# A change to a kernel

A Trainium2 kernel in raw Bass. Each change is traced through the code before it is run; then its result is given, and at the end why.

## The inputs

From the reference program:

~~~python
D_MODEL = 1024
BATCH = 1
SEQ = 256
DEPTH = 2
CHUNK = 64
N_A = DEPTH // 2
N_B = DEPTH - N_A
N_DENSE = (DEPTH + 1) // 2
N_MOE = DEPTH // 2
CONV_WIDTH = 31
HEAD_DIM = 64
N_HEADS = D_MODEL // HEAD_DIM
N_KV_HEADS = 4
GROUP = N_HEADS // N_KV_HEADS
WINDOW_CHUNKS = 2
NUM_BUCKETS = 32
MAX_DISTANCE = 128
D_FF = 2816
N_EXPERTS = 8
TOP_K = 2
D_FF_EXPERT = 3584
EPS = 1e-6
kernel_name = "yoco_conformer_swa_sink_moe"
_drawn_inputs = setup_inputs
def setup_inputs(seed: int = 0) -> dict:
    key = jax.random.key(seed)
    ks = jax.random.split(key, 32)
    f32 = jnp.float32
    def nrm(k, shape, fan_in):
        return jax.random.normal(k, shape, f32) * (fan_in ** -0.5)
    def gain(k, shape):
        return jnp.ones(shape, f32) + 0.01 * jax.random.normal(k, shape, f32)
    def small(k, shape, scale=0.01):
        return scale * jax.random.normal(k, shape, f32)
    D = D_MODEL
    return {
        "x": jax.random.normal(ks[0], (BATCH, SEQ, D), f32),
        "norm_mix_g": gain(ks[1], (DEPTH, D)),
        "norm_ffn_g": gain(ks[2], (DEPTH, D)),
        "conv_pw1_w": nrm(ks[3], (N_A, D, 2 * D), D),
        "conv_pw1_b": small(ks[4], (N_A, 2 * D)),
        "conv_dw_w": nrm(ks[5], (N_A, CONV_WIDTH, D), CONV_WIDTH),
        "conv_dw_b": small(ks[6], (N_A, D)),
        "conv_ln_g": gain(ks[7], (N_A, D)),
        "conv_ln_b": small(ks[8], (N_A, D)),
        "conv_pw2_w": nrm(ks[9], (N_A, D, D), D),
        "conv_pw2_b": small(ks[10], (N_A, D)),
        "kv_norm_g": gain(ks[11], (D,)),
        "w_k": nrm(ks[12], (D, N_KV_HEADS * HEAD_DIM), D),
        "w_v": nrm(ks[13], (D, N_KV_HEADS * HEAD_DIM), D),
        "w_q": nrm(ks[14], (N_B, D, N_HEADS * HEAD_DIM), D),
        "attn_sinks": small(ks[15], (N_B, N_HEADS), 0.5),
        "w_o": nrm(ks[16], (N_B, N_HEADS * HEAD_DIM, D), N_HEADS * HEAD_DIM),
        "rel_bias": small(ks[17], (NUM_BUCKETS, N_HEADS), 0.5),
        "ffd_w_gate": nrm(ks[18], (N_DENSE, D, D_FF), D),
        "ffd_w_up": nrm(ks[19], (N_DENSE, D, D_FF), D),
        "ffd_w_down": nrm(ks[20], (N_DENSE, D_FF, D), D_FF),
        "moe_router_w": nrm(ks[21], (N_MOE, D, N_EXPERTS), D),
        "moe_router_b": small(ks[22], (N_MOE, N_EXPERTS)),
        "moe_w_gate": nrm(ks[23], (N_MOE, N_EXPERTS, D, D_FF_EXPERT), D),
        "moe_w_up": nrm(ks[24], (N_MOE, N_EXPERTS, D, D_FF_EXPERT), D),
        "moe_w_down": nrm(ks[25], (N_MOE, N_EXPERTS, D_FF_EXPERT, D), D_FF_EXPERT),
        "final_norm_g": gain(ks[26], (D,)),
    }
def setup_inputs(seed=0):
    import zlib
    import numpy as np
    out = dict(_drawn_inputs(seed))
    spreads = {}
    factors = {'kv_norm_g': 8.0,
     'attn_sinks': 64.0,
     'final_norm_g': 31.468,
     'conv_ln_b': 2.895,
     'moe_router_b': 8.0}
    for name, (base, spread) in spreads.items():
        noise = np.random.default_rng([zlib.crc32(name.encode()), seed]).standard_normal(out[name].shape)
        drawn = base * np.exp(spread * noise) if base else spread * noise
        out[name] = __import__('jax').numpy.asarray(drawn.astype(out[name].dtype))
    for name, factor in factors.items():
        out[name] = (out[name] * factor).astype(out[name].dtype)
    return out
~~~

## The kernel

This version passes the check below. Parts that the changes do not touch are left out, as marked.

~~~python
import math
from contextlib import ExitStack
import numpy as np
import concourse.bass as bass
from concourse import mybir
P = 128
S = 256
D = 1024
TT = S // P
DC = D // P
HALF = 512
CONV = 31
# ... lines 13 to 20 left out
E, F_EXP = 8, 3584
EB = F_EXP // HALF
# ... lines 23 to 34 left out
U_MOE = U_O + O_UNITS
PASS_UNITS = 6 * EB
PASS_HALVES = 2 * PASS_UNITS
MAX_PASSES = 11
# ... lines 39 to 46 left out
I32 = mybir.dt.int32
# ... lines 48 to 76 left out
def trunk(nc, x, norm_mix_g, norm_ffn_g, conv_pw1_w, conv_pw1_b, conv_dw_w, conv_dw_b, conv_ln_g,
# ... lines 78 to 81 left out
    with ctx:
        def sb(name, shape, dt=F32):
            return ctx.enter_context(nc.sbuf_tensor(name, shape, dt))
        def sem(name):
            return ctx.enter_context(nc.semaphore(name))
        ring = sb("ring", [P, RING, UNIT])
        wh = sb("wh", [P, SPLITS, HUNIT], F32R)
        wl = sb("wl", [P, SPLITS, HUNIT], F32R)
        both = sb("both", [P, 2 * CHUNK + 2 * DC * S], F32R)
        ath = sb("ath", [P, 4, P], F32R)
        atl = sb("atl", [P, 4, P], F32R)
        hnl = sb("hnl", [P, TT, D], F32R)
        yh = sb("yh", [P, D], F32R)
# ... lines 95 to 101 stand in the diff
        prob = sb("prob", [P, 2, TT, GROUP, BAND])
        bias = sb("bias", [P, 2, TT, GROUP, BAND])
        gB = sb("gB", [P, D])
        rw = sb("rw", [P, DC, E])
        nsinks = sb("nsinks", [P, HEADS])
        X = sb("X", [P, TT, D])
        R1 = sb("R1", [P, 2048])
        R2 = sb("R2", [P, DC * (S + CONV - 1)])
        R3 = sb("R3", [P, 3136])
        ident = sb("ident", [P, P])
        ones = sb("ones", [P, P])
        cv = sb("cv", [P, CV_ROWS])
        sinks = sb("sinks", [P, HEADS])
        rb = sb("rb", [P, E])
        ss = sb("ss", [P, 5, TT])
        ms = sb("ms", [P, 5, TT])
        rstd = sb("rstd", [P, 5, TT])
        mhalf = sb("mhalf", [P, TT])
        eps = sb("eps", [P, 1])
# ... lines 121 to 128 stand in the diff
        upad = R2[:, :].rearrange("p (k s) -> p k s", k=DC)
        sq = R2[:, 0:2048].rearrange("p (k s) -> p k s", k=DC)
        dw = R3[:, 2816:3072].rearrange("p (k w) -> p k w", k=DC)
        rows = R3[:, 0:1024]
        pw2_bias = R3[:, 0:1024]
        cvrows = R3[0:CV_ROWS, 1024:1152]
        sig = R3[:, 1024:1536].rearrange("p (b s) -> p b s", b=2)
        vA = R3[:, 1536:1536 + DVE_CHUNKS * S].rearrange("p (k s) -> p k s", k=DVE_CHUNKS)
# ... lines 137 to 140 left out
        diag = R3[:, 2560:2816].rearrange("p (t c) -> p t c", t=TT)
# ... lines 142 to 148 left out
        fsil = R3[:, 0:1024].rearrange("p (b c) -> p b c", b=2)
        fact = R3[:, 1024:2048].rearrange("p (b j s) -> p b j s", b=2, j=2)
        frest = R2[:, 0:2048].rearrange("p (b a c s) -> p b a c s", b=2, a=2, c=2)
        QT = R2[:, 0:2048].rearrange("p (k s) -> p k s", k=DC)
        KT = R3[:, 0:CHUNK + KV_HEADS * S]
        KTg = KT[:, CHUNK:].rearrange("p (j a s) -> p j a s", j=2, a=2)
        VB = R3[:, 1088:2112].rearrange("p (c d) -> p c d", c=4)
        probT = R1[:, :].rearrange("p (b t h q) -> p b t h q", b=2, t=TT, h=GROUP)
        softm = small[:, 0:192].rearrange("p (g v t h) -> p g v t h", g=KV_HEADS, v=6, t=TT)
        xgh = both[:, 2 * CHUNK + 2 * D:2 * CHUNK + 3 * D].rearrange("p (k s) -> p k s", k=DC)
        xgl = both[:, 2 * CHUNK + 3 * D:2 * CHUNK + 4 * D].rearrange("p (k s) -> p k s", k=DC)
        hn = prob[:, :, :, :, :].rearrange("p b t h k -> p b (t h k)")
# ... lines 161 to 171 stand in the diff
            return col(a).rearrange("p (t e) -> p t e", t=TT)
        logit, best, first, second = by_tile(0), by_tile(16), by_tile(32), by_tile(48)
        bestf, mask, rankm, comb = by_tile(64), by_tile(80), by_tile(96), by_tile(112)
        gap, gexp, g1, g2 = col(128, 2), col(130, 2), col(132, 2), col(134, 2)
        over, cum, wide, extra = col(136, 8), col(144, 8), col(152, 8), col(160, 4)
        tabf = col(200, 36)
        best_i = tab[:, 40:56].bitcast(U32).rearrange("p (t e) -> p t e", t=TT)
# ... lines 179 to 223 left out
        dve = sem("dve_chain")
# ... lines 225 to 243 left out
        hnh_ready = sem("hnh_ready")
        hnl_ready = sem("hnl_ready")
# ... lines 246 to 249 left out
        dgap = sem("gap_ready")
        egap = sem("gap_exp")
        mask_ready = sem("mask_ready")
        rank_done = sem("rank_done")
        table_ready = sem("table_ready")
        slots_ready = sem("slots_ready")
        rows_done = sem("rows_done")
        rows_ready = sem("rows_ready")
# ... lines 258 to 264 stand in the diff
        bias_cut = sem("bias_cut")
        q_high = sem("q_high")
        q_low = sem("q_low")
        q_ready = sem("q_ready")
# ... lines 269 to 277 left out
        place_done = sem("place_done")
        place_ready = sem("place_ready")
# ... lines 280 to 283 left out
        y_high = sem("y_high")
        y_low = sem("y_low")
        o_done = sem("o_done")
        o_added = sem("o_added")
# ... lines 288 to 295 left out
        def product_done(eng, n, later=0):
            if n < U_FFD:
                eng.wait_ge(units_used, n + 1)
            else:
                eng.wait_ge(halves_used, later * PASS_HALVES + half_no(n, 1) + 1)
        dense_at = {u: U_FFD + n for n, u in enumerate(dense_units())}
        expert_at = {u: U_MOE + n for n, u in enumerate(expert_units())}
# ... lines 303 to 324 left out
        def _(sp):
# ... lines 326 to 332 left out
            for t in range(TT):
                sp.dma_start(X[:, t, :], x[0, t * P:(t + 1) * P, :]).then_inc(x_in[t], 16)
# ... lines 335 to 382 left out
            sp.wait_ge(table_ready, 1)
            passes = sp.value_load(tab[0:1, 32:33], min_val=E, max_val=MAX_PASSES)
# ... lines 385 to 390 left out
            for t in range(TT):
                for half in range(2):
                    cols = slice(half * HALF, (half + 1) * HALF)
                    sp.wait_ge(final_ready, 2 * t + half + 1)
                    sp.dma_start(out[0, t * P:(t + 1) * P, cols], X[:, t, cols]).then_inc(stored, 16)
            sp.wait_ge(stored, 16 * 2 * TT)
        @block.gpsimd
        def _(pool):
            pool.memset(ident[:, :], 0.0).then_inc(consts, 1)
            pool.memset(ones[:, :], 1.0 / D).then_inc(consts, 1)
# ... lines 401 to 404 left out
            pool.affine_select(out=ident[:, :], in_=ident[:, :], compare_op=ALU.not_equal, fill=1.0, base=0,
                               pattern=[[-1, P]], channel_multiplier=1).then_inc(consts, 1)
# ... lines 407 to 422 left out
                root(1, t)
            pool.wait_ge(var_done, TT)
            pool.memset(ones[:, :], 1.0).then_inc(consts, 1)
            for t in range(TT):
# ... lines 427 to 432 stand in the diff
                               pattern=[[1, P]], channel_multiplier=-1).then_inc(consts, 1)
            pool.memset(KT[:, 0:CHUNK], 0.0).then_inc(kv_pads, 1)
            pool.memset(VB[0:64, 0, :], 0.0).then_inc(kv_pads, 1)
            pool.wait_ge(bias_out, 16)
            def load_bias(g):
                src = bass.AP(tensor=scratch.tensor, offset=GROUP * g * CHUNK * DELTAS + CHUNK - 1,
# ... lines 439 to 449 left out
            for g in range(KV_HEADS):
                pool.wait_ge(rden_ready, g + 1)
                for t in range(TT):
                    pool.tensor_tensor(prob[:, g % 2, t], prob[:, g % 2, t],
                                       spread(softm[:, g, 5, t, :].rearrange("p (h a) -> p h a", a=1), 2, BAND),
                                       ALU.mult).then_inc(prob_ready, 1)
                if g < 2:
                    pool.wait_ge(biased, 2 * g + 2)
                    load_bias(g + 2)
                    cut_bias(g + 2)
            for t in range(TT):
# ... lines 461 to 466 stand in the diff
        def _(sa):
            vectors = [(CV_MIX0, norm_mix_g.rearrange("l (k p) -> (l k) p", p=P)),
                       (CV_FFN0, norm_ffn_g.rearrange("l (k p) -> (l k) p", p=P)),
                       (CV_KV, kv_norm_g.rearrange("(k p) -> k p", p=P)),
# ... lines 471 to 486 left out
            def norm_out(n, dst, gain):
                for k in (0, 1, 4, 5):
                    sa.wait_ge(xT_done, 4 * n + k // 2 + 1)
                    sa.mul(dst[:, k, :], xT_bank(k), cv[:, gain + k:gain + k + 1]).then_inc(hT_act, 1)
# ... lines 491 to 494 left out
            def make_taps(some):
                for m, (c, w) in some:
                    if m >= DIAGS:
                        sa.wait_ge(tap_used, m - DIAGS + 1)
                    sa.mul(taps[:, m % DIAGS, :], ident[:, :], dw[:, c, w:w + 1]).then_inc(tap_act, 1)
# ... lines 500 to 524 left out
            for t in range(TT):
                for part, (lo, hi) in enumerate(((0, DVE_CHUNKS), (DVE_CHUNKS, DC))):
                    sa.wait_ge(vc_ready, 2 * t + part + 1)
# ... lines 528 to 540 left out
            def high_parts(n, later=0):
                for h in range(2):
# ... lines 543 to 546 left out
                    sa.copy(wh[:, place(n, h), :], ring_half(n, h)).then_inc(wh_ready, 1)
            def norm_high(n, dst, gain):
                for k in range(DC):
                    sa.wait_ge(xT_done, 4 * n + k // 2 + 1)
                    sa.mul(dst[:, k, :], xT_bank(k), cv[:, gain + k:gain + k + 1]).then_inc(h_high, 1)
            def fact_high(i):
# ... lines 553 to 555 left out
                sa.copy(fact_parts(i)[0], fact[:, i % 2]).then_inc(facth_ready, 1)
# ... lines 557 to 560 left out
            for i in range(FB):
# ... lines 562 to 564 left out
                for c in range(2):
                    sa.copy(frest[:, i % 2, 0, c, :], PB[4 + c][:, S:]).then_inc(frest_ready, 1)
# ... lines 567 to 570 left out
                for c in range(2):
                    sa.copy(frest[:, i % 2, 1, c, :], PB[6 + c][:, S:]).then_inc(frest_ready, 1)
# ... lines 573 to 582 left out
            for k in range(DC):
                if k % 2 == 0:
                    sa.wait_ge(h_low, DC + k + 2)
                sa.mul(qh[:, k, :], xT_bank(k), cv[:, CV_MIX1 + k:CV_MIX1 + k + 1]).then_inc(q_high, 1)
# ... lines 587 to 592 left out
            sa.copy(VB[:, 1:4:2, :], PB[1][:, :].rearrange("p (c d) -> p c d", c=2)).then_inc(v_evicted, 1)
            high_parts(U_Q + 1)
            def queries(g):
                product_done(sa, U_Q + g)
                sa.mul(QT[:, 2 * g:2 * g + 2, :], q_bank(g)[:, :], HD ** -0.5).then_inc(q_ready, 1)
# ... lines 598 to 605 left out
            def probs_T(g):
                for t in range(TT):
                    sa.wait_ge(pT_done, TT * g + t + 1)
                    sa.copy(probT[:, g % 2, t], PB[own_bank(g) + t][:, :]).then_inc(pT_act, 1)
# ... lines 610 to 628 left out
            def router_in_T(t):
                sa.wait_ge(hrT_done, t + 1)
                sa.copy(tokens(hrT[:, 0:4, :], t), PB[4 + 2 * t][:, :].rearrange("p (k s) -> p k s", k=4))\
                    .then_inc(hrT_act, 1)
            def token_high(t):
                sa.wait_ge(hn_ready, t + 1)
                sa.wait_ge(rstd_ready, 3 * TT + t + 1)
                sa.mul(hnh[:, t, :], hn[:, t, :], rstd[:, 3, t:t + 1]).then_inc(hnh_ready, 1)
            norm_square(3, 0, R1)
            router_in_T(0)
            norm_square(3, 1, R1)
            router_in_T(1)
            token_high(0)
            high_parts(expert_at["g", 0, 1])
# ... lines 643 to 651 stand in the diff
                    sa.wait_ge(gathered, 2 * i + q + 1)
                    sa.copy(xgh[:, 4 * q:4 * q + 4, :], PB[5 + q][:, :].rearrange("p (k s) -> p k s", k=4))\
                        .then_inc(xgh_ready, 1)
            def split_high(i, kind, b):
                for part in range(2):
                    high_parts(expert_at[kind, b, part], i)
            def silu(i, b):
                product_done(sa, expert_at["g", b, 1], i)
                sa.activation(act, PB[0][:, :], ACT.Silu).then_inc(sil_ready, 1)
            def act_high(i, b):
# ... lines 662 to 697 stand in the diff
            with sa.Fori(0, final) as i:
                expert_pass(i, False)
            with sa.Fori(final, passes) as i:
                expert_pass(i, True)
            for t in range(TT):
                sa.wait_ge(x_final, t + 1)
                sa.activation(R1[:, t * D:(t + 1) * D], X[:, t, :], ACT.Square,
                              accum_out=ss[:, 4, t:t + 1]).then_inc(squares, 1)
        @block.tensor
        def _(pe):
            used = [0]
            def consume(ins):
                used[0] += 1
                ins.then_inc(units_used, 1)
# ... lines 712 to 717 left out
            pe.transpose(PB[0][:, 0:CV_ROWS], cvrows, ident[0:CV_ROWS, 0:CV_ROWS]).then_inc(cv_T, 1)
# ... lines 719 to 950 left out
            for t in range(TT):
                pe.wait_ge(hrT_act, t + 1)
                pe.wait_ge(hrT_dve, t + 1)
                for k in range(DC):
                    mm = pe.matmul(PB[t][:, 0:E], hrT[:, k, t * P:(t + 1) * P], rw[:, k, :],
# ... lines 956 to 959 left out
            pe.wait_ge(consts, 10)
            pe.matmul(PB[2][:, 0:E], tri, mask[:, 0, :], start=True, stop=True)
            pe.matmul(PB[2][:, E:2 * E], tri, mask[:, 1, :], start=True, stop=False)
            pe.matmul(PB[2][:, E:2 * E], ones[:, :], mask[:, 0, :], start=False, stop=True).then_inc(rank_done, 1)
# ... lines 964 to 971 stand in the diff
                            mm = pe.matmul(PB[5 + half][:, :], pick[:, t, :],
# ... lines 973 to 981 stand in the diff
                    mm.then_inc(gathered, 1)
            def expert_in(i, kind, b):
                bank = PB[0 if kind == "g" else 1]
                if b:
                    pe.wait_ge(sil_ready if kind == "g" else act_ready, i * EB + b)
                for part in range(2):
                    n = expert_at[kind, b, part]
                    if kind == "g" and b == 0:
                        pe.wait_ge(xgl_ready, 2 * i + (part + 1))
                    for h in range(2):
                        split_done(pe, n, h, i)
                        for q in range(2):
                            k = 4 * part + 2 * h + q
# ... lines 995 to 997 left out
            def expert_out(i, b, parts_of=range(2)):
                pe.wait_ge(atl_ready, i * EB + (b + 1))
                for part in parts_of:
                    n = expert_at["d", b, part]
                    for h in range(2):
                        split_done(pe, n, h, i)
                        j = 2 * part + h
                        for half in range(2):
                            mm = three_passes(PB[3 + half][:, :], (ath[:, j, :], atl[:, j, :]),
                                              parts(n, h, slice(half * HALF, (half + 1) * HALF)),
                                              b == 0 and j == 0, b == EB - 1 and j == 3)
                        mm.then_inc(halves_used, 1)
            def transpose_act(i, b):
                pe.wait_ge(act_ready, i * EB + (b + 1))
# ... lines 1012 to 1058 stand in the diff
            with pe.Fori(0, final) as i:
                expert_pass(i, False)
            with pe.Fori(final, passes) as i:
                expert_pass(i, True)
            assert used[0] == U_FFD
        @block.vector
        def _(ve):
            chain = [0]
            def link(ins):
                chain[0] += 1
                ins.then_inc(dve, 1)
                ve.wait_ge(dve, chain[0])
# ... lines 1071 to 1085 left out
            def add_mix(n, t):
# ... lines 1087 to 1090 left out
                for half in range(2):
                    xs = X[:, t, half * HALF:(half + 1) * HALF]
                    ve.tensor_tensor(xs, x_bank(t, half)[:, :], xs, ALU.add).then_inc(x_upd, 1)
# ... lines 1094 to 1109 left out
            for t in range(TT):
                ve.tensor_tensor(X[:, t, :], X[:, t, :], pw2_bias, ALU.add).then_inc(x_biased, 1)
            ve.wait_ge(cv_ready, 2)
            def glu(c):
                ve.wait_ge(sig_ready, c + 1)
                ve.scalar_tensor_tensor(out=upad[:, c, CONV - 1:], in0=PB[c // 2 % 2][:, (c % 2) * S:(c % 2 + 1) * S],
                                        scalar=cv[:, CV_PW1B + c:CV_PW1B + c + 1], in1=sig[:, c % 2, :],
                                        op0=ALU.add, op1=ALU.mult).then_inc(glu_ready, 1)
            def conv_tap(c, w):
                v = v_chunk(c)
                if w == 0:
                    ins = ve.tensor_scalar(v, upad[:, c, 0:S], dw[:, c, 0:1], cv[:, CV_DWB + c:CV_DWB + c + 1],
                                           ALU.mult, ALU.add)
                else:
                    ins = ve.scalar_tensor_tensor(out=v, in0=upad[:, c, w:w + S], scalar=dw[:, c, w:w + 1], in1=v,
# ... lines 1125 to 1131 left out
            for m, (c, w) in enumerate(vector_taps()):
# ... lines 1133 to 1140 left out
                ins = conv_tap(c, w)
                if w == CONV - 1:
                    ins.then_inc(v_dve, 1)
                else:
                    ins.then_inc(dve, 1)
# ... lines 1146 to 1163 left out
            def low_parts(n, later=0):
                for h in range(2):
                    ve.wait_ge(wh_ready, later * PASS_HALVES + (half_no(n, h) + 1))
                    ve.tensor_tensor(wl[:, place(n, h), :], ring_half(n, h), wh[:, place(n, h), :].bitcast(F32),
                                     ALU.subtract).then_inc(wl_ready, 1)
            norm_parts = [0]
            def norm_low(high_part, low_part, gain):
                for k in range(DC):
# ... lines 1172 to 1174 left out
                    ve.scalar_tensor_tensor(out=low_part[:, k, :], in0=xT_bank(k), scalar=cv[:, gain + k:gain + k + 1],
                                            in1=high_part[:, k, :].bitcast(F32), op0=ALU.mult,
                                            op1=ALU.subtract).then_inc(h_low, 1)
            ve.wait_ge(router_in, 32)
            ve.tensor_tensor(rw[:, :, :], rw[:, :, :],
                             spread(cv[:, CV_FFN1:CV_FFN1 + DC].rearrange("p (k a) -> p k a", a=1), 2, E),
                             ALU.mult).then_inc(rwg_ready, 1)
            ve.wait_ge(late_in, 32)
            ve.tensor_scalar(nsinks[:, :], sinks[:, :], -1.0, None, ALU.mult).then_inc(nsinks_ready, 1)
# ... lines 1184 to 1191 left out
            for i in range(FB):
                product_done(ve, dense_at["g", i])
                for c in range(2):
                    ve.wait_ge(frest_ready, 4 * i + c + 1)
                    ins = ve.tensor_tensor(fsil[:, i % 2, c * S:(c + 1) * S], PB[4 + c][:, 0:S], frest[:, i % 2, 0, c, :],
                                           ALU.add)
                ins.then_inc(fsum_ready, 1)
# ... lines 1199 to 1204 left out
                ve.tensor_tensor(fact[:, i % 2].rearrange("p j s -> p (j s)"),
                                 fact[:, i % 2].rearrange("p j s -> p (j s)"), fsil[:, i % 2, :],
                                 ALU.mult).then_inc(fact_ready, 1)
# ... lines 1208 to 1222 left out
            for k in range(DC):
                if k % 2 == 0:
                    ve.wait_ge(q_high, k + 2)
                ve.scalar_tensor_tensor(out=ql[:, k, :], in0=xT_bank(k), scalar=cv[:, CV_MIX1 + k:CV_MIX1 + k + 1],
                                        in1=qh[:, k, :].bitcast(F32), op0=ALU.mult, op1=ALU.subtract)\
                    .then_inc(q_low, 1)
            low_parts(U_Q)
            product_done(ve, U_KV)
# ... lines 1231 to 1233 left out
            product_done(ve, U_KV + 1)
            ve.tensor_copy(VB[64:128, 0, :], PB[1][0:64, 0:S]).then_inc(v_evicted, 1)
            ve.tensor_copy(VB[0:64, 2, :], PB[1][64:128, 0:S]).then_inc(v_evicted, 1)
            ve.tensor_copy(VB[64:128, 2, :], PB[1][0:64, S:2 * S]).then_inc(v_evicted, 1)
            low_parts(U_Q + 1)
            low_parts(U_Q + 2)
# ... lines 1240 to 1245 stand in the diff
            link(ve.memset(tabf[:, 16 + E:16 + MAX_PASSES], float(P)))
            def softmax_front(g):
                ve.wait_ge(bias_in[g], 64)
                ve.wait_ge(bias_cut, g + 1)
# ... lines 1250 to 1252 left out
                for r in range(2):
                    ve.tensor_tensor(prob[:, g % 2, :, r::2, :],
                                     PB[own_bank(g) + r][:, :].rearrange("p (t h k) -> p t h k", t=TT, h=2),
                                     bias[:, g % 2, :, r::2, :], ALU.add).then_inc(biased, 1)
                ve.wait_ge(biased, 2 * g + 2)
                link(ve.tensor_reduce(softm[:, g, 0], prob[:, g % 2], AX.X, ALU.max))
# ... lines 1259 to 1263 left out
                ve.tensor_tensor(softm[:, g, 2], softm[:, g, 1], sk, ALU.add).then_inc(nmax_ready, 1)
            def softmax_sum(g):
                ve.wait_ge(exp_done, g + 1)
                link(ve.tensor_tensor(softm[:, g, 3], softm[:, g, 3], softm[:, g, 4], ALU.add))
                ve.reciprocal(softm[:, g, 5], softm[:, g, 3]).then_inc(rden_ready, 1)
            def heads_out(g):
# ... lines 1270 to 1275 left out
                ve.tensor_tensor(lo, o, hi.bitcast(F32), ALU.subtract).then_inc(o_ready, 1)
# ... lines 1277 to 1301 left out
            def token_low(t):
                ve.wait_ge(hnh_ready, t + 1)
                ve.scalar_tensor_tensor(out=hnl[:, t, :], in0=hn[:, t, :], scalar=rstd[:, 3, t:t + 1],
                                        in1=hnh[:, t, :].bitcast(F32), op0=ALU.mult,
                                        op1=ALU.subtract).then_inc(hnl_ready, 1)
# ... lines 1307 to 1322 left out
            ve.tensor_tensor(mask, first, second, ALU.add).then_inc(mask_ready, 1)
            ve.tensor_tensor(gap.rearrange("p (t a) -> p t a", a=1), best[:, :, 1:2], best[:, :, 0:1], ALU.subtract)\
                .then_inc(dgap, 1)
            token_low(1)
            ve.wait_ge(mask_ready, 1)
            ve.wait_ge(rank_done, 1)
            link(ve.scalar_tensor_tensor(out=rankm, in0=PB[2][:, 0:2 * E].rearrange("p (t e) -> p t e", t=TT),
                                         scalar=1.0, in1=mask, op0=ALU.add, op1=ALU.mult))
            link(ve.tensor_scalar(rankm, rankm, -1.0, None, ALU.add))
# ... lines 1332 to 1365 stand in the diff
                    ve.tensor_tensor(xgl[:, 4 * q:4 * q + 4, :], PB[5 + q][:, :].rearrange("p (k s) -> p k s", k=4),
                                     xgh[:, 4 * q:4 * q + 4, :].bitcast(F32), ALU.subtract).then_inc(xgl_ready, 1)
            def split_low(i, kind, b):
                for part in range(2):
                    low_parts(expert_at[kind, b, part], i)
            link(ve.tensor_scalar(over, PB[3][:, 0:E], float(P), None, ALU.is_gt))
            link(ve.tensor_tensor_scan(cum, ones[:, 0:E], over, 0.0, ALU.mult, ALU.add))
            link(ve.tensor_tensor(wide, over, iota[:, 0:E], ALU.mult))
            for j in range(MAX_PASSES - E):
                link(ve.scalar_tensor_tensor(out=best[:, 0, :], in0=cum, scalar=float(j + 1), in1=wide,
                                             op0=ALU.is_equal, op1=ALU.mult, accum_out=tabf[:, E + j:E + j + 1]))
            link(ve.tensor_scalar(tabf[:, 32:33], cum[:, E - 1:E], float(E), None, ALU.add))
            link(ve.tensor_scalar(tabf[:, 33:34], cum[:, E - 1:E], float(E - 1), None, ALU.add))
# ... lines 1379 to 1388 stand in the diff
                ve.wait_ge(ath_ready, i * EB + (b + 1))
                ve.tensor_tensor(atl[:, :, :], PB[2][:, :].rearrange("p (j s) -> p j s", j=4),
                                 ath[:, :, :].bitcast(F32), ALU.subtract).then_inc(atl_ready, 1)
            def gate_up(i, b):
# ... lines 1393 to 1401 stand in the diff
                gate_up(i, 0)
                split_low(i, "u", 1)
                act_low(i, 0)
                split_low(i, "d", 0)
                gate_up(i, 1)
                for b in range(2, EB):
                    split_low(i, "g", b)
                    split_low(i, "u", b)
# ... lines 1410 to 1446 stand in the diff
                root_done(4, t)
                ve.scalar_tensor_tensor(out=X[:, t, cols], in0=X[:, t, cols], scalar=rstd[:, 4, t:t + 1],
                                        in1=gF[:, cols], op0=ALU.mult, op1=ALU.mult).then_inc(final_ready, 1)
            ve.wait_ge(gf_in, 16)
# ... lines 1451 to 1460 left out
    half, exact = BUCKETS // 2, BUCKETS // 4
# ... lines 1462 to 1483 left out
~~~

## The check

Each version is built for the chip and then run in the instruction-level simulator with its race detector on. The run must end, and the outputs must be finite and agree with the reference within bounds. A version can fail by a data race, a semaphore race, a deadlock, NaN or inf, wrong values, a read of memory that it has not written, or a refusal by the build. The simulator fills memory that was never written with NaN and refuses most reads of bytes that still belong to an earlier tile. The race detector takes semaphore waits and drains, with what follows from them, as order. Queue order serves between TensorE's matmuls and transposes, except in the row-tile case below; on another engine it does not order a compute instruction's write after an earlier compute instruction's read, whatever the distance. It also counts as data races, when nothing orders them, two engines on one PSUM bank and 32-partition quadrant, reads included; two matmuls from different row tiles of one tiling mode into one bank and quadrant; and two Pool instructions in which different Q7 cores both read or both write the same 16 partitions, the cores being counted from each operand's start partition. A wait on an engine's compute instruction covers its earlier compute instructions. Most reads of SBUF or PSUM bytes last written under another tensor's name are refused, padding included.

## Change 1, to the kernel above

~~~diff
--- before.py
+++ after.py
@@ -95,7 +95,7 @@
         yl = sb("yl", [P, D], F32R)
         pick = sb("pick", [P, TT, P], F32R)
         placeT = sb("placeT", [P, S], F32R)
-        gate_slot = sb("gate_slot", [P, 1])
+        gate_now = sb("gate_now", [P, 1])
         xg_rows = sb("xg_rows", [P, D])
         qh = sb("qh", [P, DC, S], F32R)
         ql = sb("ql", [P, DC, S], F32R)
@@ -121,8 +121,18 @@
         warm = sb("warm", [P, 2])
         small = sb("small", [P, 236])
         tab = sb("tab", [P, 64], I32)
+        row_next = sb("row_next", [P, 1], I32)
+        row_now = sb("row_now", [P, 1], I32)
+        row_seen = sb("row_seen", [P, 3])
+        slot_i = sb("slot_i", [P, 2], I32)
+        slot_sums = sb("slot_sums", [P, 4])
+        slot_no = sb("slot_no", [P, 2])
+        spare_row = sb("spare_row", [P, 1])
+        token_cols = sb("token_cols", [P, TT, 3])
         PB = [ctx.enter_context(nc.psum_tensor(f"bank{b}", [P, HALF], F32)) for b in range(8)]
         scratch = nc.dram_tensor("bias_scratch", [HEADS, CHUNK, DELTAS], F32).ap()
+        token_rows = nc.dram_tensor("token_rows", [S + P, D], F32).ap()
+        sum_rows = nc.dram_tensor("sum_rows", [S + P, D], F32).ap()
         hT = R1[:, :].rearrange("p (k s) -> p k s", k=DC)
         hTb = both[:, CHUNK:CHUNK + 2 * DC * S].rearrange("p (k a s) -> p k a s", k=DC, a=2)
         hTh, hTl = hTb[:, :, 0, :], hTb[:, :, 1, :]
@@ -161,11 +171,11 @@
         hnh = both[:, CHUNK:CHUNK + TT * D].rearrange("p (t d) -> p t d", t=TT)
         hrT = R2[:, 0:2048].rearrange("p (k s) -> p k s", k=DC)
         act = R3[:, 0:512]
-        pickg = R3[:, 1280:1536].rearrange("p (t s) -> p t s", t=TT)
         iota = R3[:, 2816:3072]
         tri = R3[:, 2368:2496]
         iota_i = R3[:, 2112:2368].bitcast(I32)
         gF = R2[:, 0:1024]
+        y_rows = R2[:, 1024:2048]
         def col(a, n=TT * E):
             return small[:, a:a + n]
         def by_tile(a):
@@ -258,7 +268,21 @@
         gathered = sem("gathered")
         xgh_ready = sem("xgh_ready")
         xgl_ready = sem("xgl_ready")
-        gates_ready = sem("gates_ready")
+        gains_ready = sem("gains_ready")
+        gate_step = sem("gate_step")
+        cols_ready = sem("cols_ready")
+        slot_count = sem("slot_count")
+        idx_done = sem("idx_done")
+        idx_ready = sem("idx_ready")
+        gate_moved = sem("gate_moved")
+        idx_moved = sem("idx_moved")
+        sums_begun = sem("sums_begun")
+        tokens_out = sem("tokens_out")
+        hn_scaled = sem("hn_scaled")
+        rows_in = sem("rows_in")
+        y_ready = sem("y_ready")
+        y_added = sem("y_added")
+        x_back = [sem(f"x_back{t}") for t in range(TT)]
         counts_done = sem("counts_done")
         rwg_ready = sem("rwg_ready")
         nsinks_ready = sem("nsinks_ready")
@@ -427,6 +451,7 @@
                 root(2, t)
             pool.wait_ge(xT_done, 3 * 4)
             pool.iota(iota_i, pattern=[[1, S]], base=0, channel_multiplier=0).then_inc(consts, 1)
+            pool.iota(slot_i[:, :], pattern=[[-P, 2]], base=0, channel_multiplier=1).then_inc(slot_count, 1)
             pool.memset(tri, 1.0).then_inc(consts, 1)
             pool.wait_ge(consts, 9)
             pool.affine_select(out=tri, in_=tri, compare_op=ALU.is_gt, fill=0.0, base=0,
@@ -461,6 +486,45 @@
                 pool.wait_ge(x_upd, B_X + 2 * (t + 1))
                 pool.tensor_tensor(hn[:, t, :], X[:, t, :], gB[:, :], ALU.mult).then_inc(hn_ready, 1)
                 root(3, t)
+            pool.wait_ge(gains_ready, 1)
+            for t in range(TT):
+                pool.tensor_scalar(first[:, t, :], first[:, t, :], g1[:, t:t + 1], None, ALU.mult)
+                ins = pool.tensor_scalar(second[:, t, :], second[:, t, :], g2[:, t:t + 1], None, ALU.mult)
+            ins.then_inc(gate_step, 1)
+            pool.wait_ge(gate_step, 1)
+            pool.tensor_tensor(comb, first, second, ALU.add).then_inc(gate_step, 1)
+            pool.wait_ge(gate_step, 2)
+            pool.tensor_copy(token_cols[:, :, 2:3], comb[:, :, 0:1]).then_inc(cols_ready, 1)
+            pool.wait_ge(hnh_ready, TT)
+            pool.wait_ge(hnl_ready, TT)
+            for t in range(TT):
+                pool.tensor_scalar(hn[:, t, :], hn[:, t, :], rstd[:, 3, t:t + 1], None, ALU.mult).then_inc(hn_scaled, 1)
+            pool.wait_ge(hn_scaled, TT)
+            for t, part in enumerate((0, 1, 0)):
+                pool.dma_start(token_rows[t * P:(t + 1) * P, :], hn[:, part, :]).then_inc(tokens_out, 16)
+            for t, part in enumerate((0, 1, 0)):
+                pool.dma_start(sum_rows[t * P:(t + 1) * P, :], X[:, part, :]).then_inc(sums_begun, 16)
+            pool.wait_ge(tokens_out, 48)
+            pool.wait_ge(sums_begun, 48)
+            pool.wait_ge(table_ready, 1)
+            final = pool.value_load(tab[0:1, 33:34], min_val=E - 1, max_val=MAX_PASSES - 1)
+            with pool.Fori(0, final) as i:
+                pool.wait_ge(idx_ready, i + 1)
+                pool.tensor_tensor(row_seen[:, 0:1], spare_row[:, :], spare_row[:, :], ALU.add)
+                pool.tensor_copy(row_now[:, :], row_next[:, :]).then_inc(idx_moved, 1)
+                pool.wait_ge(idx_ready, i + 2)
+                pool.tensor_tensor(row_seen[:, 1:2], spare_row[:, :], spare_row[:, :], ALU.add)
+                pool.indirect_dma_start(out=xg_rows[:, :], out_offset=None, in_=token_rows[:, :],
+                                        in_offset=bass.IndirectOffsetOnAxis(ap=row_next[:, 0:1], axis=0))\
+                    .then_inc(rows_in, 16)
+                pool.wait_ge(y_ready, 2 * i + 2)
+                pool.tensor_tensor(row_seen[:, 2:3], spare_row[:, :], spare_row[:, :], ALU.add)
+                pool.indirect_dma_start(out=sum_rows[:, :],
+                                        out_offset=bass.IndirectOffsetOnAxis(ap=row_now[:, 0:1], axis=0),
+                                        in_=y_rows[:, :], in_offset=None, compute_op=ALU.add).then_inc(y_added, 16)
+                pool.wait_ge(y_added, 16 * i + 16)
+            for t in range(TT):
+                pool.dma_start(X[:, t, :], sum_rows[t * P:(t + 1) * P, :]).then_inc(x_back[t], 16)
             for t in range(TT):
                 root(4, t)
         @block.scalar
@@ -643,9 +707,9 @@
             token_high(1)
             sa.wait_ge(dgap, 1)
             sa.activation(gexp, gap, ACT.Exp).then_inc(egap, 1)
-            def take_rows(i):
+            def take_rows():
                 for half in range(2):
-                    sa.wait_ge(rows_done, 2 * i + half + 1)
+                    sa.wait_ge(rows_done, half + 1)
                     sa.copy(xg_rows[:, half * HALF:(half + 1) * HALF], PB[5 + half][:, :]).then_inc(rows_ready, 1)
             def take_xg(i):
                 for q in range(2):
@@ -662,36 +726,43 @@
                 sa.wait_ge(actT_done, i * EB + (b + 1))
                 sa.copy(ath[:, :, :], PB[2][:, :].rearrange("p (j s) -> p j s", j=4)).then_inc(ath_ready, 1)
             def expert_pass(i, last):
-                split_high(i, "u", 0)
                 silu(i, 0)
                 split_high(i, "g", 1)
                 split_high(i, "u", 1)
                 act_high(i, 0)
                 silu(i, 1)
                 split_high(i, "d", 0)
-                sa.wait_ge(place_done, i + 1)
-                sa.copy(placeT[:, :], PB[7][:, 0:S]).then_inc(place_ready, 1)
-                sa.copy(gate_slot[:, :], PB[7][:, S:S + 1]).then_inc(place_ready, 1)
+                sa.wait_ge(idx_ready, i + 1)
+                sa.copy(gate_now[:, :], slot_sums[:, 2:3]).then_inc(gate_moved, 1)
+                if last:
+                    sa.wait_ge(place_done, 1)
+                    sa.copy(placeT[:, :], PB[7][:, 0:S]).then_inc(place_ready, 1)
                 for b in range(2, EB):
                     split_high(i, "g", b)
                     split_high(i, "u", b)
                     act_high(i, b - 1)
                     silu(i, b)
                     split_high(i, "d", b - 1)
+                if not last:
+                    product_done(sa, expert_at["u", EB - 1, 1], i)
+                    take_xg(i + 1)
                 high_parts(expert_at["d", EB - 1, 0], i)
                 act_high(i, EB - 1)
-                take_rows(i + 1)
                 high_parts(expert_at["d", EB - 1, 1], i)
-                take_xg(i + 1)
                 if not last:
                     split_high(i + 1, "g", 0)
                 product_done(sa, expert_at["d", EB - 1, 1], i)
-                sa.wait_ge(place_ready, 2 * i + 2)
                 for half in range(2):
-                    sa.mul(yh[:, half * HALF:(half + 1) * HALF], PB[3 + half][:, :], gate_slot[:, 0:1])\
-                        .then_inc(y_high, 1)
-            take_rows(0)
+                    cols = slice(half * HALF, (half + 1) * HALF)
+                    if last:
+                        sa.mul(yh[:, cols], PB[3 + half][:, :], gate_now[:, 0:1]).then_inc(y_high, 1)
+                    else:
+                        sa.mul(y_rows[:, cols], PB[3 + half][:, :], gate_now[:, 0:1]).then_inc(y_ready, 1)
+                if not last:
+                    split_high(i + 1, "u", 0)
+            take_rows()
             take_xg(0)
+            split_high(0, "u", 0)
             sa.wait_ge(table_ready, 1)
             passes = sa.value_load(tab[0:1, 32:33], min_val=E, max_val=MAX_PASSES)
             final = sa.value_load(tab[0:1, 33:34], min_val=E - 1, max_val=MAX_PASSES - 1)
@@ -964,8 +1035,8 @@
             pe.matmul(PB[3][:, 0:E], ones[:, :], mask[:, 0, :], start=True, stop=False)
             pe.matmul(PB[3][:, 0:E], ones[:, :], mask[:, 1, :], start=False, stop=True).then_inc(counts_done, 1)
             keep_busy(7, 4)
-            def gather(i):
-                pe.wait_ge(slots_ready, i + 1)
+            def gather_first():
+                pe.wait_ge(slots_ready, 1)
                 for half in range(2):
                     for t in range(TT):
                         for n, part in enumerate((hnh, hnl)):
@@ -973,9 +1044,16 @@
                                            part[:, t, half * HALF:(half + 1) * HALF],
                                            start=(t == 0 and n == 0), stop=(t == 1 and n == 1))
                     mm.then_inc(rows_done, 1)
-            def gather_T(i):
+            def slot_rows(i):
+                pe.wait_ge(slots_ready, i + 1)
+                pe.wait_ge(cols_ready, i + 1)
+                for t in range(TT):
+                    mm = pe.matmul(PB[7][:, 0:3], pick[:, t, :].bitcast(F32), token_cols[:, t, :], start=(t == 0),
+                                   stop=(t == TT - 1))
+                mm.then_inc(idx_done, 1)
+            def gather_T(i, begun):
                 for q in range(2):
-                    pe.wait_ge(rows_ready, 2 * i + q + 1)
+                    begun(q)
                     for k in range(4):
                         ch = (4 * q + k) * P
                         mm = pe.transpose(PB[5 + q][:, k * P:(k + 1) * P], xg_rows[:, ch:ch + P], ident[:, :])
@@ -1012,47 +1090,46 @@
                 for j in range(4):
                     mm = pe.transpose(PB[2][:, j * P:(j + 1) * P], act[:, j * P:(j + 1) * P], ident[:, :])
                 mm.then_inc(actT_done, 1)
-            def combine(i, t, banks=(5, 6)):
+            def combine(t, banks):
                 for half in range(2):
                     if t == 0:
-                        pe.wait_ge(y_low, 2 * i + (half + 1))
-                    elif banks[0] == 5:
-                        pe.wait_ge(o_added, i * 4 + (half + 1))
+                        pe.wait_ge(y_low, half + 1)
                     for n, part in enumerate((yh, yl)):
                         mm = pe.matmul(PB[banks[half]][:, :], placeT[:, t * P:(t + 1) * P],
                                        part[:, half * HALF:(half + 1) * HALF], start=(n == 0), stop=(n == 1))
                     mm.then_inc(o_done, 1)
             def expert_pass(i, last):
-                pe.wait_ge(gates_ready, i + 1)
-                for t in range(TT):
-                    pe.matmul(PB[7][:, S:S + 1], pickg[:, t, :], ones[:, 0:1], start=(t == 0), stop=(t == TT - 1))
-                for t in range(TT):
-                    mm = pe.transpose(PB[7][:, t * P:(t + 1) * P], pick[:, t, :].bitcast(F32), ident[:, :])
-                mm.then_inc(place_done, 1)
+                if last:
+                    for t in range(TT):
+                        mm = pe.transpose(PB[7][:, t * P:(t + 1) * P], pick[:, t, :].bitcast(F32), ident[:, :])
+                    mm.then_inc(place_done, 1)
                 for b in range(1, EB):
                     expert_in(i, "g", b)
                     transpose_act(i, b - 1)
+                    if b == EB - 1 and not last:
+                        pe.wait_ge(rows_in, 16 * i + 16)
+                        gather_T(i + 1, lambda q: None)
                     expert_in(i, "u", b)
                     expert_out(i, b - 1)
+                    if b == 3 and not last:
+                        slot_rows(i + 1)
                 transpose_act(i, EB - 1)
-                gather(i + 1)
-                expert_out(i, EB - 1, (0,))
-                gather_T(i + 1)
-                expert_out(i, EB - 1, (1,))
+                expert_out(i, EB - 1)
                 if not last:
                     expert_in(i + 1, "g", 0)
-                combine(i, 0)
-                if not last:
                     expert_in(i + 1, "u", 0)
-                    combine(i, 1)
+                    pe.wait_ge(y_ready, 2 * i + 2)
                 else:
-                    combine(i, 1, (0, 1))
+                    pe.wait_ge(place_ready, 1)
+                    combine(0, (5, 6))
+                    combine(1, (0, 1))
             pe.wait_ge(hnh_ready, TT)
             pe.wait_ge(hnl_ready, TT)
-            gather(0)
-            gather_T(0)
+            gather_first()
+            gather_T(0, lambda q: pe.wait_ge(rows_ready, q + 1))
             expert_in(0, "g", 0)
             expert_in(0, "u", 0)
+            slot_rows(0)
             pe.wait_ge(table_ready, 1)
             passes = pe.value_load(tab[0:1, 32:33], min_val=E, max_val=MAX_PASSES)
             final = pe.value_load(tab[0:1, 33:34], min_val=E - 1, max_val=MAX_PASSES - 1)
@@ -1240,6 +1317,13 @@
             ve.wait_ge(bias_out, 16)
             ve.wait_ge(nsinks_ready, 1)
             ve.wait_ge(consts, 8)
+            ve.wait_ge(slot_count, 1)
+            link(ve.tensor_copy(slot_no[:, :], slot_i[:, :]))
+            link(ve.tensor_scalar(spare_row[:, :], slot_no[:, 0:1], float(S), None, ALU.add))
+            link(ve.memset(token_cols[:, :, 1:2], 1.0))
+            for t in range(TT):
+                link(ve.tensor_scalar(token_cols[:, t, 0:1], slot_no[:, 0:1], float(t * P - S), None, ALU.add))
+            link(ve.tensor_scalar(slot_no[:, 1:2], slot_no[:, 0:1], -1.0, None, ALU.mult))
             link(ve.tensor_copy(iota, iota_i))
             link(ve.memset(tabf, 0.0))
             link(ve.tensor_copy(tabf[:, 0:E], iota[:, 0:E]))
@@ -1332,34 +1416,25 @@
             for t in range(TT):
                 ins = ve.tensor_scalar(pick[:, t, :], iota[:, 0:P], rankm[:, t, 0:1], None, ALU.is_equal)
             ins.then_inc(slots_ready, 1)
+            ve.wait_ge(egap, 1)
+            link(ve.tensor_scalar(g2, gexp, 1.0, None, ALU.add))
+            link(ve.reciprocal(g1, g2))
+            ve.tensor_tensor(g2, gexp, g1, ALU.mult).then_inc(gains_ready, 1)
             ve.wait_ge(counts_done, 1)
-            ve.wait_ge(dgap, 1)
-            def first_gates():
-                ve.wait_ge(egap, 1)
-                link(ve.tensor_scalar(g2, gexp, 1.0, None, ALU.add))
-                link(ve.reciprocal(g1, g2))
-                link(ve.tensor_tensor(g2, gexp, g1, ALU.mult))
-                for t in range(TT):
-                    link(ve.tensor_scalar(first[:, t, :], first[:, t, :], g1[:, t:t + 1], None, ALU.mult))
-                    link(ve.scalar_tensor_tensor(out=comb[:, t, :], in0=second[:, t, :], scalar=g2[:, t:t + 1],
-                                                 in1=first[:, t, :], op0=ALU.mult, op1=ALU.add))
-                for t in range(TT):
-                    ins = ve.tensor_scalar(pickg[:, t, :], iota[:, 0:P], rankm[:, t, 0:1], comb[:, t, 0:1],
-                                           ALU.is_equal, ALU.mult)
-                ins.then_inc(gates_ready, 1)
-            def pick_slots(e, r0):
+            def slots(i):
+                e = ve.value_load(tab[0:1, bass.ds(i, 1)], min_val=0, max_val=E - 1)
+                r0 = ve.value_load(tab[0:1, bass.ds(i + 16, 1)], min_val=0, max_val=P)
                 for t in range(TT):
                     ins = ve.tensor_scalar(pick[:, t, :], iota[:, bass.ds(r0, P)], rankm[:, t, bass.ds(e, 1)], None,
                                            ALU.is_equal)
                 ins.then_inc(slots_ready, 1)
-                for t in range(TT):
-                    ins = ve.tensor_scalar(pickg[:, t, :], iota[:, bass.ds(r0, P)], rankm[:, t, bass.ds(e, 1)],
-                                           comb[:, t, bass.ds(e, 1)], ALU.is_equal, ALU.mult)
-                ins.then_inc(gates_ready, 1)
-            def slots(i):
-                e = ve.value_load(tab[0:1, bass.ds(i, 1)], min_val=0, max_val=E - 1)
-                r0 = ve.value_load(tab[0:1, bass.ds(i + 16, 1)], min_val=0, max_val=P)
-                pick_slots(e, r0)
+                ve.tensor_copy(token_cols[:, :, 2:3], comb[:, :, bass.ds(e, 1)]).then_inc(cols_ready, 1)
+            def take_rows(i):
+                ve.wait_ge(idx_done, i + 1)
+                link(ve.tensor_copy(slot_sums[:, 0:3], PB[7][:, 0:3]))
+                link(ve.scalar_tensor_tensor(out=slot_sums[:, 3:4], in0=slot_sums[:, 1:2], scalar=slot_no[:, 1:2],
+                                             in1=slot_sums[:, 0:1], op0=ALU.mult, op1=ALU.add))
+                ve.tensor_tensor(row_next[:, :], slot_sums[:, 3:4], spare_row[:, :], ALU.add).then_inc(idx_ready, 1)
             def take_xg(i):
                 for q in range(2):
                     ve.wait_ge(xgh_ready, 2 * i + q + 1)
@@ -1379,10 +1454,9 @@
             ve.tensor_copy(tab[:, 0:36], tabf).then_inc(table_ready, 1)
             take_xg(0)
             low_parts(expert_at["g", 0, 1])
-            low_parts(expert_at["u", 0, 0])
-            first_gates()
-            low_parts(expert_at["u", 0, 1])
+            split_low(0, "u", 0)
             split_low(0, "g", 1)
+            take_rows(0)
             ve.wait_ge(table_ready, 1)
             passes = ve.value_load(tab[0:1, 32:33], min_val=E, max_val=MAX_PASSES)
             def act_low(i, b):
@@ -1393,9 +1467,10 @@
                 ve.wait_ge(sil_ready, i * EB + (b + 1))
                 product_done(ve, expert_at["u", b, 1], i)
                 ve.tensor_tensor(act, PB[1][:, :], act, ALU.mult).then_inc(act_ready, 1)
-            def add_share(i, t, banks=(5, 6)):
+            def add_share(t, banks):
+                ve.wait_ge(x_back[t], 16)
                 for half in range(2):
-                    ve.wait_ge(o_done, i * 4 + (2 * t + half + 1))
+                    ve.wait_ge(o_done, 2 * t + half + 1)
                     xs = X[:, t, half * HALF:(half + 1) * HALF]
                     ve.tensor_tensor(xs, PB[banks[half]][:, :], xs, ALU.add).then_inc(o_added, 1)
             def expert_pass(i, last):
@@ -1410,37 +1485,38 @@
                     act_low(i, b - 1)
                     split_low(i, "d", b - 1)
                     gate_up(i, b)
-                    if b == 3:
-                        ve.wait_ge(place_done, i + 1)
+                    if not last and b == 2:
                         slots(i + 1)
+                    if not last and b == 3:
+                        ve.wait_ge(gate_moved, i + 1)
+                        ve.wait_ge(idx_moved, i + 1)
+                        take_rows(i + 1)
+                if not last:
+                    take_xg(i + 1)
                 low_parts(expert_at["d", EB - 1, 0], i)
                 act_low(i, EB - 1)
                 low_parts(expert_at["d", EB - 1, 1], i)
-                take_xg(i + 1)
                 if not last:
                     split_low(i + 1, "g", 0)
-                for half in range(2):
-                    cols = slice(half * HALF, (half + 1) * HALF)
-                    ve.wait_ge(y_high, 2 * i + (half + 1))
-                    ve.scalar_tensor_tensor(out=yl[:, cols], in0=PB[3 + half][:, :], scalar=gate_slot[:, 0:1],
-                                            in1=yh[:, cols].bitcast(F32), op0=ALU.mult,
-                                            op1=ALU.subtract).then_inc(y_low, 1)
-                if not last:
                     split_low(i + 1, "u", 0)
-                add_share(i, 0)
-                if last:
-                    ve.wait_ge(o_added, i * 4 + 2)
+                    split_low(i + 1, "g", 1)
+                else:
+                    for half in range(2):
+                        cols = slice(half * HALF, (half + 1) * HALF)
+                        ve.wait_ge(y_high, half + 1)
+                        ve.scalar_tensor_tensor(out=yl[:, cols], in0=PB[3 + half][:, :], scalar=gate_now[:, 0:1],
+                                                in1=yh[:, cols].bitcast(F32), op0=ALU.mult,
+                                                op1=ALU.subtract).then_inc(y_low, 1)
+                    add_share(0, (5, 6))
+                    ve.wait_ge(o_added, 2)
                     ve.nop().then_inc(x_final, 1)
-                    add_share(i, 1, (0, 1))
-                else:
-                    split_low(i + 1, "g", 1)
-                    add_share(i, 1)
+                    add_share(1, (0, 1))
             final = ve.value_load(tab[0:1, 33:34], min_val=E - 1, max_val=MAX_PASSES - 1)
             with ve.Fori(0, final) as i:
                 expert_pass(i, False)
             with ve.Fori(final, passes) as i:
                 expert_pass(i, True)
-            ve.wait_ge(o_added, passes * 4)
+            ve.wait_ge(o_added, 4)
             ve.nop().then_inc(x_final, 1)
             def final_scale(t, half):
                 cols = slice(half * HALF, (half + 1) * HALF)
~~~

### Trace

1. Hunks in order.
 - SBUF: `gate_slot` becomes `gate_now`. New small tensors are `row_next`, `row_now`, `row_seen`, `slot_i`, `slot_sums`, `slot_no`, `spare_row`, `token_cols`. New DRAM tensors `token_rows` and `sum_rows` have 384 rows each.
 - Views: `pickg` goes, and `y_rows` is R2[1024:2048].
 - Semaphores: `gates_ready` goes and about sixteen are added.
 - Pool: `slot_i` iota, gate products, `hn` scaling, DRAM fills, and a loop over `final` that gathers and scatter-adds; then `x_back`.
 - ACT: `take_rows` runs once, `gate_now` copy, `y_rows` instead of `yh` before the last pass, `u` split moved to the pass end.
 - PE: `slot_rows` into PB[7], `gather_T` at b == 6, `combine` only in the last pass.
 - DVE: slot constants, `slots` at b == 2, `take_rows` at b == 3, shares only in the last pass.

2. Index arithmetic. `slot_i` column 0 is p. `spare_row` is p+256, `token_cols` column 0 is token-256, column 1 is 1, and `slot_no` column 1 is -p. An occupied slot sums to (row-256, 1, gate): `-p + row - 256 + 256 + p` = row. An empty slot gives 256+p with gate 0. Indices run 0..383, inside both DRAM tensors, and are unique within one DMA, as the Trainium skill's DMA page demands for accumulating scatters. Rows 256..383 are filled by the third DMA (`(0, 1, 0)`), so no unwritten row is gathered.

3. Operands of `slot_rows`. `pick` is bitcast to F32 and `token_cols` is F32, so the types match; the output is three columns of one bank. Columns 0 and 1 come from the DVE before its first `slots_ready`, column 2 from Pool before `cols_ready`; PE waits for both. Every column is written.

4. Gates. Pool waits `gains_ready`, raised after the DVE has passed `mask_ready`, so rewriting `first` and `second` follows the mask's reads. `gate_step` 1 then 2 order the product, sum and copy. Does losing `ve.wait_ge(dgap, 1)` expose the later scratch write into `best[:, 0, :]`? The DVE now waits `egap`, which ACT raises after its own `dgap` wait, so the gap read is covered. The `egap` wait cannot lock: ACT needs only `hnh` work and `dgap`, both already past.

5. `hn` in-place scaling. Its other readers are `token_high` and `token_low`. `hnh_ready` and `hnl_ready` at TT cover both. `hn_scaled`, `tokens_out` 48 and `sums_begun` 48 close the DRAM fills; each waits for the full total.

6. `pick` and `token_cols` rewritten in `slots(i + 1)`. The DVE has already passed `idx_done` i+1 in `take_rows(i)`, which covers `gather_first` and `slot_rows(i)`. It also covers Pool's `cols_ready` and the write of `comb`. First trip: cols 1 by Pool, then 2 by DVE, ordered through PE. `slots_ready` behaves alike.

7. Does pass 0 lock? DVE at b=2 does `slots(1)`. At b=3, after `gate_up(0, 3)`, `take_rows(1)` needs `gate_moved` 1 (ACT before its b loop), `idx_moved` 1 (Pool at loop start) and `idx_done` 2. PE raises that after `expert_out(0, 2)`, whose `atl` and split halves the DVE supplied before `gate_up(0, 3)`. Pool then sees `idx_ready` 2 and gathers; PE at b=6 waits `rows_in` 16 after `transpose_act(5)`. ACT reaches `take_xg(1)` after u 6. No circle appears. The split order g, u, d per block still matches PE's consumption; the bodies of `split_done` and the ring waits are left out.

8. `row_next`. The gather in iteration i reads it; the next write is `take_rows(i + 2)`. Before that the DVE passed `take_xg(i + 1)`, hence `xgh_ready`, `gathered` and PE's `rows_in` wait: the DMA is complete. The `row_now` copy is covered by `idx_moved`. Does Pool's scatter read `row_now` after the copy finishes? `idx_ready` i+2 follows the DVE's wait on `idx_moved` i+1, so yes. Its overwrite follows `y_added` 16i+16.

9. `slot_sums` and `gate_now`. The DVE waits `gate_moved` before overwriting, and that also follows its own last read through `idx_ready`. ACT rewrites `gate_now` in pass i+1 after its own scaling read in pass i, which queue order does not serve. `act_high(i + 1, 0)` waits `actT_done`, raised by PE after `pe.wait_ge(y_ready, 2 * i + 2)`. That closes it. The read after the copy is covered by the loop ACT `wh_ready`, DVE `wl_ready`, PE product, ACT `product_done`, in the last pass too.

10. `y_rows`. Could ACT write it in pass i+1 while the scatter of pass i still reads? Pool passes `y_added` before gather i+1. ACT's later `take_xg(i + 2)` depends on `rows_in` of that gather, before its `y_rows` mul. The last pass writes `yh` instead. The first write follows the router's reads of hrT by far earlier PE waits. gF keeps columns 0..1023.

11. `xg_rows`. Gather i overwrites what `gather_T(i)` read; `idx_ready` i+2 follows `idx_done` i+2, raised later on PE. `xgh` is rewritten after `product_done(u, 6, 1)`, PE's last reader; `xgl` follows `xgh_ready`.

12. PSUM. PB[7]: the DVE reads columns 0:3, and the next PE write is `slot_rows` or the last pass's transposes. For the reads in the loop, PE in between waits `xgl_ready` of `take_xg(i + 1)`, later on the DVE queue. PB[3], PB[4]: `y_ready` stops PE before the next `expert_out`. PB[5], PB[6]: previous readers are covered by `xgl_ready`, before `combine` too. In the last pass the DVE reads PB[3+half] only after `y_high`, with ACT by then on the other bank.

13. `row_seen` is rewritten each trip and never read. The earlier writes are covered by `idx_moved`, which the DVE waits on before the `idx_ready` Pool then awaits. All Pool operands begin at partition 0, so the Q7 cores keep their own partitions.

14. Last pass and end. `passes` = `final` + 1, since both come from the same `cum`. Counts start from zero: `place_done` 1, `place_ready` 1, `y_high` 2, `y_low` 2, `o_done` 4, `o_added` 4. `x_back[t]` has one DMA each; `add_share` waits 16 before adding to X. `sum_rows` holds X plus all earlier passes, so each contribution enters once. Lines 385 to 390 of SP, which may load gF, are left out.

15. Weighing: no printed place yields a fault. The riskiest access is Pool's indirect pair in the loop, with `row_next` rewritten behind it; `take_xg(i + 1)` through `rows_in`, and `y_added`, close it. Remaining doubt lies in omitted waits and in the builder's handling of indirect accumulate in a loop. The forecast is a pass.

Verdict before the run: it passes the check (chance of passing: 76 in 100).

### Result

The version failed with a data race.

~~~text
RaceCondition: Single-core race (core 0)
READ(slot_sums) without proper synchronization with prior op WRITE(slot_sums) which is DVE instruction #656, but this READ is only synchronized with DVE instructions through #654.
Prior Instruction I-7953 : DVE TensorCopy wait:S[idx_done]>=R[DVE_tmp_7950] out=[dt.float32@slot_sums_set:[[4, 128], [1, 3]]] in=[dt.float32@bank7_set:[[512, 128], [1, 3]]]  update:S[dve_chain]++1
Current Instruction I-7955 : DVE TensorScalarPtr wait:S[dve_chain]>=237 out=[dt.float32@slot_sums_set+3:[[4, 128], [1, 1]]] in=[dt.float32@slot_sums_set+1:[[4, 128], [1, 1]], dt.float32@slot_no_set+1:[[2, 128], [1, 1]], dt.float32@slot_sums_set:[[4, 128], [1, 1]]] op0=AluOpType.mult reverse0=False op1=AluOpType.add reverse1=False apply_transpose=False is_tensor_scalar_addr=False is_scalar_tensor_tensor=True is_tensor_tensor_scan=False negate_second_output=False  update:S[dve_chain]++1
~~~

## Trying a fix

The message names two DVE instructions of `take_rows`. I-7953 copies PB[7] into `slot_sums[:, 0:3]` (#656). I-7955 multiplies and adds those columns; its wait is `dve_chain` >= 237, and it is ordered after DVE work only through #654. I-7953's own wait uses a register, so the call is `take_rows(i + 1)` inside the loop. `link` takes its target from `chain[0]`, a Python count fixed when the body is built. Each trip adds two increments, but the target stays 237, so from the second trip it is met before the copy. The change set this off by placing links in a `Fori` body; the second link there, on `slot_sums[:, 3:4]`, has the same slip. The other printed links lie outside the loops. Targets that grow with the pass would repair it; a semaphore used by `take_rows` alone gives 2i+1 and 2i+2.

~~~diff
--- before.py
+++ after.py
@@ -273,4 +273,5 @@
         cols_ready = sem("cols_ready")
         slot_count = sem("slot_count")
+        sum_step = sem("sum_step")
         idx_done = sem("idx_done")
         idx_ready = sem("idx_ready")
@@ -1432,7 +1433,9 @@
             def take_rows(i):
                 ve.wait_ge(idx_done, i + 1)
-                link(ve.tensor_copy(slot_sums[:, 0:3], PB[7][:, 0:3]))
-                link(ve.scalar_tensor_tensor(out=slot_sums[:, 3:4], in0=slot_sums[:, 1:2], scalar=slot_no[:, 1:2],
-                                             in1=slot_sums[:, 0:1], op0=ALU.mult, op1=ALU.add))
+                ve.tensor_copy(slot_sums[:, 0:3], PB[7][:, 0:3]).then_inc(sum_step, 1)
+                ve.wait_ge(sum_step, 2 * i + 1)
+                ve.scalar_tensor_tensor(out=slot_sums[:, 3:4], in0=slot_sums[:, 1:2], scalar=slot_no[:, 1:2],
+                                        in1=slot_sums[:, 0:1], op0=ALU.mult, op1=ALU.add).then_inc(sum_step, 1)
+                ve.wait_ge(sum_step, 2 * i + 2)
                 ve.tensor_tensor(row_next[:, :], slot_sums[:, 3:4], spare_row[:, :], ALU.add).then_inc(idx_ready, 1)
             def take_xg(i):
~~~

`take_rows(0)` waits for 1 and 2, and `take_rows(i + 1)` for 2i+3 and 2i+4, exactly the totals after its copy and its multiply-add, so both reads are ordered in every trip. Only the DVE raises `sum_step`, and each increment follows the wait before it, so no lock or semaphore race comes with it. It takes one more semaphore. The remaining risk is a later fault in the Pool loop's indirect DMAs, which the first stop may have hidden. Chance of passing: 77 in 100.

The patched version passed the check.

The pass confirms the cause: with waits that grow by two per pass, `take_rows` runs clean in each trip, and no later fault showed. The patch cures the fault. Each wait stands where a `link` stood and gives the order that the reads need, so no overlap or part of the change is given up; the price is one semaphore. The printed lines show no other place to mend. The patched version was not run on a chip.

## Why change 1 failed

A wait for at least a count orders an instruction only if the count cannot be reached without it. That rule follows from the wait itself. Nothing printed resets `dve_chain`, and `final` is at least 7, so a second trip always comes.

A chip could be exposed too: the Trainium skill's VectorE page measures stale same-engine reads after a write with no semaphore, despite the drain. A stale sum would give a wrong `row_next`, so wrong rows would be gathered and added (not run).

In the kernel before the change, every printed `link` call stands outside the `Fori` loops, so each wait it builds runs once.

The trace in hindsight. Step 9 is where the miss lies. It settles only when `slot_sums` may be overwritten, "The DVE waits `gate_moved` before overwriting", and never orders the copy before the DVE instruction that reads its result, nor that instruction's sum before `row_next` is computed. Step 2 computes `-p + row - 256 + 256 + p` as if each operand had landed, and step 7 runs only pass 0, where the fixed count still works.

The silent assumption was that `link` orders its neighbours on every trip. Its printed body shows a Python list counter and a constant wait; every other wait printed in the new code of the `Fori(0, final)` bodies carries `i`. Tracing `take_rows(i + 1)` for `i = 1` would have shown it.

Step 15's "no printed place yields a fault" therefore falls, and its doubt was aimed at omitted lines and indirect DMA. The trace named no fault at all.

To carry over. When a helper that waits on a build-time counter moves into a `Fori` body, evaluate its wait on the second trip: a fixed threshold on a semaphore that is never reset orders only the first, and VectorE queue order does not make a read after a write safe.
